# A change to a kernel

A Trainium2 kernel in raw Bass. Each change is traced through the code before it is run; then its result is given, and at the end why.

## The inputs

From the reference program:

~~~python
D_MODEL = 1024
BATCH = 1
SEQ = 512
DEPTH = 1
DEC_BATCH = 1
DEC_SEQ = 32
PAST_LEN = 128
CHUNK = 64
SSM_WIDTH = D_MODEL // 2
SSM_GROUP = 16
SSM_GROUPS = SSM_WIDTH // SSM_GROUP
SSM_STATE = 64
DT_MIN = 1e-3
DT_MAX = 1e-1
POOL_WIDTH = D_MODEL // 2
POOL_WINDOWS = (2, 4, 8, 16)
POOL_GROUPS = len(POOL_WINDOWS)
POOL_GROUP_IN = POOL_WIDTH // POOL_GROUPS
POOL_GROUP_OUT = D_MODEL // POOL_GROUPS
POOL_HIST = max(POOL_WINDOWS) - 1
N_BRANCHES = 2
IN_WIDTH = SSM_WIDTH + POOL_WIDTH + N_BRANCHES * D_MODEL
N_EXPERT_GROUPS = 4
EXPERTS_PER_GROUP = 8
N_EXPERTS = N_EXPERT_GROUPS * EXPERTS_PER_GROUP
TOP_K_INNER = 2
D_EXPERT = D_MODEL // 2
EPS = 1e-6
kernel_name = 'hybrid_s5_pool_hmoe_stream_step'
~~~

The reference program's inputs, by name, type and shape:

~~~text
x_prompt: float32 [1, 512, 1024]
x_sample: float32 [1, 32, 1024]
state_ssm_re: float32 [1, 1, 32, 64]
state_ssm_im: float32 [1, 1, 32, 64]
cache_pool: float32 [1, 1, 15, 512]
g_mix: float32 [1, 1024]
w_in: float32 [1, 1024, 3072]
ssm_a_re: float32 [1, 32, 64]
ssm_a_im: float32 [1, 32, 64]
ssm_log_dt: float32 [1, 32]
ssm_b_re: float32 [1, 32, 64, 16]
ssm_b_im: float32 [1, 32, 64, 16]
ssm_c_re: float32 [1, 32, 16, 64]
ssm_c_im: float32 [1, 32, 16, 64]
ssm_d: float32 [1, 32, 16]
w_glu_a: float32 [1, 512, 1024]
w_glu_b: float32 [1, 512, 1024]
pool_w: float32 [1, 4, 128, 256]
pool_scale: float32 [1, 1024]
w_out: float32 [1, 1024, 1024]
g_ffn: float32 [1, 1024]
w_router_group: float32 [1, 1024, 4]
w_router_expert: float32 [1, 1024, 4, 8]
w_exp_gate: float32 [1, 32, 1024, 512]
w_exp_up: float32 [1, 32, 1024, 512]
w_exp_down: float32 [1, 32, 512, 1024]
g_final: float32 [1024]
~~~

## The kernel

This version passes the check below. Parts that the changes do not touch are left out, as marked.

~~~python
from contextlib import ExitStack
import concourse.bass as bass
from concourse import mybir
ALU = mybir.AluOpType
ACT = mybir.ActivationFunctionType
F32 = mybir.dt.float32
I32 = mybir.dt.int32
X = mybir.AxisListType.X
P = 128
D = 1024
SEQ, DEC = 512, 32
NT = SEQ + DEC
TT = 5
ROWS = [128, 128, 128, 128, 32]
KD = D // P
L = 8
NC = NT // L
PC = SEQ // L
G, N, Q = 32, 64, 16
NJ = G // 2
HIST = 15
# ... lines 22 to 26 left out
EPS = 1e-6
BIG = 3.0e38
MAIN = NE * TILE
NROWS = -(-(MAIN + 2 * NT + TILE) // P) * P
# ... lines 31 to 79 stand in the diff
          ("out3", "dve"), ("x2t2", "act"), ("out4", "dve"), ("x2t3", "act"), ("x2t4", "act"),
          ("lg", "dve"), ("rank", "dve")]
NUM = {name: i for i, (name, _) in enumerate(TASKS)}
def emptied_by(owner, i):
    return sum(1 for _, o in TASKS[:i + 1] if o == owner)
def encoder_step(nc, a, out):
# ... lines 86 to 92 stand in the diff
        kd = nc.dram_tensor("k_taps", (P, 512), F32).ap()
# ... lines 94 to 101 stand in the diff
        def slot(s):
            return at(s * SLOT, SLOT)
        def pair(i):
            return ps[:, 2 * (i % 4):2 * (i % 4) + 2, :]
        ident, tri = misc(M_ID, 128), misc(M_TRI, 128)
        prm = misc(M_PAR, 92)
        hist_t = misc(M_HIST, 60).rearrange("p (g c) -> p g c", g=4)
        powers = misc(M_PW, 288).rearrange("p (r t j) -> p r t j", r=2, t=9)
        a4 = misc(M_A4, 64).rearrange("p (j o i) -> p j o i", j=NJ, o=2)
        ss, rstd = misc(M_SS, TT), misc(M_SS + 8, TT)
# ... lines 112 to 116 left out
        x_tok = at(O_XTOK, TT * D).rearrange("p (i d) -> p i d", i=TT)
        g_b = at(O_GB, D)
        xn_t = at(O_XNT, KD * NT).rearrange("p (k t) -> p k t", k=KD)
        sgs = at(O_SGS, 8 * NT).rearrange("p (m t) -> p m t", m=8)
        sgp = at(O_SGP, 8 * NT).rearrange("p (m t) -> p m t", m=8)
        m_t = at(O_MT, 8 * NT).rearrange("p (m t) -> p m t", m=8)
        u_t = at(O_UT, 4 * NT).rearrange("p (m t) -> p m t", m=4)
        up_t = at(O_UPT, 4 * UPW).rearrange("p (g c) -> p g c", g=4)
        z_t = at(O_Z, 4 * NT).rearrange("p (g t) -> p g t", g=4)
        cpow = [at(O_CPOW + r * NJ * 144, NJ * 144) for r in range(2)]
        usq, v_all = at(O_USQ, G * NC), at(O_V, NJ * 2 * NC)
        v = v_all.rearrange("p (j r c) -> p j r c", j=NJ, r=2)
# ... lines 129 to 159 stand in the diff
        junk1 = at(O_JUNK, D)
        ring = [at(o, SLOT) for o in RING]
        xg = [at(O_XN2 + n * D, D) for n in range(2)]
# ... lines 163 to 167 left out
        def small(*shape):
            words = 1
# ... lines 170 to 194 left out
        counts = small(NE)
        tab_f = small(2, EXTRA, NE)
        rank_mul = small(TT, NE)
# ... lines 198 to 206 stand in the diff
        emptied = {"act": sem("emptied_act"), "dve": sem("emptied_dve")}
        squares, mean_sq, root, xn_ready = sem("squares"), sem("mean_sq"), sem("root"), sem("xn_ready")
        step_dve, step_pool, ss_ready = sem("step_dve"), sem("step_pool"), sem("ss_ready")
        bbd_ready, cpow_ready, s_ready = sem("bbd_ready"), sem("cpow_ready"), sem("s_ready")
        hpad_zero, hpad_ready, scan_step, fin_ready = sem("hpad_zero"), sem("hpad_ready"), sem("scan_step"), sem("fin_ready")
        halo_ready, z_ready = sem("halo_ready"), sem("z_ready")
        gated, merged = sem("gated"), sem("merged")
        squares2, mean2, root2, xn2_ready = sem("squares2"), sem("mean2"), sem("root2"), sem("xn2_ready")
        neg_ready, exp_ready, chosen_ready, rows_ready = sem("neg_ready"), sem("exp_ready"), sem("chosen_ready"), sem("rows_ready")
        scattered, counts_ready = sem("scattered"), sem("counts_ready")
        outs_done = sem("outs_done")
        xg_in = [sem("xg_in0"), sem("xg_in1")]
        w_arr = [sem(f"expert_w_in{n}") for n in range(NS)]
        xt_done, xt_ready = sem("xg_turned"), sem("xg_t_ready")
        gu_done, gu_copied, gu_turned = sem("gate_up_done"), sem("gate_up_copied"), sem("gate_up_turned")
        silu_ready, h_ready, down_done, y_ready = sem("silu_ready"), sem("h_ready"), sem("down_done"), sem("y_ready")
        y_stored = [sem("y_stored0"), sem("y_stored1")]
        ov_x, ov_w, ov_y = sem("overflow_x_in"), sem("overflow_w_in"), sem("overflow_y_stored")
        ov_done = sem("overflow_done")
        gathered = [sem(f"gathered{i}") for i in range(TT)]
        sum_ready, squares3, mean3, root3, final_ready = sem("sum_ready"), sem("squares3"), sem("mean3"), sem("root3"), sem("final_ready")
        def psum_waits(eng, name):
            eng.wait_ge(psum_ready, NUM[name] + 1)
        experts = [a[f"w_exp_{n}"][0].rearrange("e (p k) n -> e p (k n)", p=P) for n in ("gate", "up", "down")]
        def w_slot(s, k):
            return slot(s).rearrange("p (k n) -> p k n", k=k)
# ... lines 233 to 245 left out
                        body(i, e_row, eng.snap(count, min_val=1, max_val=NE * EXTRA + 1))
                        eng.reg_add(count, count, 1)
# ... lines 248 to 277 stand in the diff
            psum_waits(sp, "po7")
            sp.wait_ge(emptied["dve"], emptied_by("dve", NUM["po7"]))
            for l in range(4):
                load(l)
            psum_waits(sp, "out4")
            for l in range(4, 7):
                load(l)
            psum_waits(sp, "lg")
            load(7)
            sp.wait_ge(scattered, 16 * 2 * TT)
            for j in range(2):
                sp.dma_start(xg[j], x_rows[j * P:(j + 1) * P, :]).then_inc(xg_in[j], 16)
            for l in range(NS, 3 * NE):
                e, kind = divmod(l - NS, 3)
                if kind == 2:
                    sp.wait_ge(down_done, e + 1)
                else:
                    sp.wait_ge(gu_done, e + 1)
                load(l)
                if l % 6 == 4 and l // 6 + 1 < NP:
                    j = l // 6 + 1
                    sp.wait_ge(xt_done, j - 1)
                    sp.dma_start(xg[j % 2], x_rows[j * P:(j + 1) * P, :]).then_inc(xg_in[j % 2], 16)
            sp.wait_ge(counts_ready, 1)
            def more(i, row, n):
                sp.wait_ge(ov_done, n)
                sp.dma_start(xg[0][0:TILE], x_rows[bass.ds(row, TILE), :]).then_inc(ov_x, 16)
                for kind in range(3):
                    src = experts[kind][bass.ds(i // EXTRA, 1)].rearrange("o p n -> (o p) n")
                    sp.dma_start(ring[kind], src).then_inc(ov_w, 16)
            overflow(sp, more)
            for i in range(TT):
# ... lines 310 to 316 stand in the diff
            def step(ins):
                done[0] += 1
                ins.then_inc(step_pool, 1)
                pool.wait_ge(step_pool, done[0])
# ... lines 321 to 333 left out
                    pool.memset(inv[:, gi, c:c + 1], 1.0 / min(w, c + 1))
            pool.iota(ebase, pattern=[[TILE, NE]], base=0, channel_multiplier=0,
# ... lines 336 to 342 stand in the diff
            with pool.Fori(MAIN // P, NROWS // P) as n:
                pool.dma_start(y_rows[bass.ds(n * P, P), :], zeros).then_inc(rows_zeroed, 16)
# ... lines 345 to 362 stand in the diff
                src, span, n = up_t[:, gi, :], 1, 0
                while span < w:
# ... lines 365 to 373 left out
                pool.tensor_tensor(z[:, SEQ:NT], z[:, SEQ:NT], up_t[:, gi, 2 * HIST + SEQ:UPW],
                                   ALU.subtract).then_inc(z_ready, 1)
            pool.wait_ge(z_ready, 4)
            for m in range(8):
                pool.wait_ge(emptied["dve"], emptied_by("dve", NUM[f"ga{m}"]))
                pool.tensor_tensor(t1[m % 2], t1[m % 2], sgs[:, m, :], ALU.mult).then_inc(gated, 1)
# ... lines 380 to 386 stand in the diff
                    pool.indirect_dma_start(
                        out=x_rows, out_offset=bass.IndirectOffsetOnAxis(ap=rows_i[:ROWS[i], i, k:k + 1], axis=0),
                        in_=xn2[:ROWS[i], i, :], in_offset=None).then_inc(scattered, 16)
# ... lines 390 to 394 left out
            for par in range(2):
                pool.wait_ge(y_stored[par], 32 * NP)
# ... lines 397 to 413 left out
        def _(act):
            def load(dst, src, s):
                act.dma_start(dst, src).then_inc(s, 16)
            def emptying(ins):
                ins.then_inc(emptied["act"], 1)
            load(g_b, a["g_mix"][0:1].to_broadcast((P, D)), g_in)
            par_dst = [(0, "ssm_a_re"), (16, "ssm_a_im"), (32, "state_ssm_re"), (48, "state_ssm_im")]
            for r, name in par_dst:
                src = a[name][0] if name[:3] == "ssm" else a[name][0, 0]
                load(par_rows[r:r + 16, :], src.rearrange("(j g) n -> j (g n)", g=2), small_in)
            load(dt_rows, a["ssm_log_dt"][0].rearrange("(j g) -> j g", g=2), small_in)
# ... lines 425 to 449 stand in the diff
                src = pair(NUM[f"xt{i}"]).rearrange("p h (k t) -> p (h k) t", k=4)
                emptying(act.activation(xn_t[:, :, i * P:i * P + r], src[:, :, 0:r], ACT.Copy))
            def halves(ap):
                return ap.rearrange("p (h t) -> p h t", h=2)
# ... lines 454 to 488 stand in the diff
                if m >= 2:
# ... lines 490 to 496 stand in the diff
                if i:
                    act.wait_ge(squares2, i)
                act.activation(junk1[:ROWS[i]], x_tok[:ROWS[i], i, :], ACT.Square,
                               accum_out=ss[:ROWS[i], i:i + 1]).then_inc(squares2, 1)
                act.wait_ge(mean2, i + 1)
                act.activation(rstd[:ROWS[i], i:i + 1], ss[:ROWS[i], i:i + 1], ACT.Sqrt).then_inc(root2, 1)
            def x2t(i):
                psum_waits(act, f"x2t{i}")
# ... lines 505 to 518 left out
            def x_out(par, turned):
                act.wait_ge(xt_done, turned)
                act.activation(xg_t[par].rearrange("p (h k) t -> p h (k t)", h=2), ps[:, 0:2, :],
                               ACT.Copy).then_inc(xt_ready, 1)
            def gate_up_out(par, done):
                act.wait_ge(gu_done, done)
                act.activation(gu_rows[par], ps[:, 2 + par, :], ACT.Copy).then_inc(gu_copied, 1)
# ... lines 526 to 556 left out
        def _(dve):
            done = [0]
            def step(ins):
                done[0] += 1
                ins.then_inc(step_dve, 1)
                dve.wait_ge(step_dve, done[0])
# ... lines 563 to 571 left out
            def inverse_root(mean, r):
                tmp = misc(M_SS + 16, TT)[0:r.shape[0], 0:r.shape[1]]
                step(dve.reciprocal(r, r))
                tt(tmp, r, r, ALU.mult)
                tt(tmp, tmp, mean, ALU.mult)
                ts(tmp, tmp, -0.5, ALU.mult, 1.5, ALU.add)
                tt(r, r, tmp, ALU.mult)
            taken = [0]
            def empty(ins, read=False):
                taken[0] += 1
                ins.then_inc(emptied["dve"], 1)
                if read:
                    dve.wait_ge(emptied["dve"], taken[0])
            step(dve.memset(ss, 1.0))
            dve.memset(rstd, 1.0).then_inc(ss_ready, 1)
            dve.wait_ge(small_in, 16 * 8)
# ... lines 588 to 610 stand in the diff
                ts(dst, z, 87.0, ALU.min, -87.0, ALU.max)
                ts(k, dst, 1.4426950408889634, ALU.mult, 12582912.0, ALU.add)
# ... lines 613 to 684 left out
            tt(k_re, k_re, den, ALU.mult)
            tt(k_im, t_b, lr, ALU.mult)
# ... lines 687 to 692 stand in the diff
            cmul(bbar[:, 0], bbar[:, 1], k_re.unsqueeze(2).to_broadcast(wide), k_im.unsqueeze(2).to_broadcast(wide),
                 b_in[:, 0], b_in[:, 1], tmp)
            dve.wait_ge(toep_zero, 1)
# ... lines 696 to 719 left out
            psum_waits(dve, "kt")
            empty(dve.tensor_copy(k_sb, pair(NUM["kt"])[:, 0, :]), read=True)
            for b in range(4):
# ... lines 723 to 729 stand in the diff
                                      pair(NUM[f"uc{r}"])[0:NC].rearrange("c h (g q) -> c h g q", g=G)))
            dve.wait_ge(taps_out, 16)
            for r in range(3):
                psum_waits(dve, f"v{r}")
# ... lines 734 to 751 left out
            with dve.Fori(1, PC) as c:
                prev = v[:, :, :, bass.ds(c - 1, 1)].rearrange("p j r c -> p j (r c)")
                here = v[:, :, :, bass.ds(c, 1)].rearrange("p j r c -> p j (r c)")
                dve.tensor_tensor(scan_tmp, a4, prev.unsqueeze(2).to_broadcast(four), ALU.mult).then_inc(scan_step, 1)
                dve.wait_ge(scan_step, c * 3 - 2)
                dve.tensor_reduce(scan_red, scan_tmp, X, ALU.add).then_inc(scan_step, 1)
                dve.wait_ge(scan_step, c * 3 - 1)
                dve.tensor_tensor(here, here, scan_red, ALU.add).then_inc(scan_step, 1)
                dve.wait_ge(scan_step, c * 3)
            dve.wait_ge(hpad_zero, 1)
            for g in range(2):
                row = slice(64 * g, 64 * g + 64)
                dve.tensor_copy(hpad[row, :, :, g, 1:PC], v[row, :, :, 0:PC - 1]).then_inc(hpad_ready, 1)
                dve.tensor_copy(hpad[row, :, :, g, PC], before_sample()[row]).then_inc(hpad_ready, 1)
                dve.tensor_copy(hpad[row, :, :, g, PC + 1:NC], v[row, :, :, PC:NC - 1]).then_inc(hpad_ready, 1)
# ... lines 767 to 780 stand in the diff
                psum_waits(dve, f"ga{m}")
                dve.wait_ge(emptied["act"], emptied_by("act", NUM[f"gb{m}"]))
# ... lines 783 to 785 left out
                                        ALU.mult))
                psum_waits(dve, f"po{m}")
# ... lines 788 to 793 stand in the diff
                x_i = x_tok[:r, i, :].rearrange("p (h n) -> p h n", h=2)
                empty(dve.tensor_tensor(x_i, pair(NUM[f"out{i}"])[:r], x_i, ALU.add), read=True)
                dve.wait_ge(squares2, i + 1)
                mean, root_i = ss[:r, i:i + 1], rstd[:r, i:i + 1]
                dve.tensor_scalar(mean, mean, 1.0 / D, EPS, ALU.mult, ALU.add).then_inc(mean2, 1)
                dve.wait_ge(mean2, i + 1)
                dve.wait_ge(root2, i + 1)
                inverse_root(mean, root_i)
# ... lines 802 to 808 stand in the diff
            psum_waits(dve, "lg")
            lg_ps = pair(NUM["lg"])[:, 0, 0:TT * 36].rearrange("p (i n) -> p i n", i=TT)
# ... lines 811 to 899 left out
            dve.wait_ge(g_in, 48)
            for i in range(TT):
# ... lines 902 to 909 left out
                mean, root_i = ss[:r, i:i + 1], rstd[:r, i:i + 1]
                dve.tensor_scalar(mean, mean, 1.0 / D, EPS, ALU.mult, ALU.add).then_inc(mean3, 1)
# ... lines 912 to 917 left out
        def _(pe):
            def begin(name):
                i = NUM[name]
                if i >= 4:
                    owner = TASKS[i - 4][1]
                    pe.wait_ge(emptied[owner], emptied_by(owner, i - 4))
                return pair(i)
# ... lines 925 to 941 stand in the diff
                for k in range(KD):
# ... lines 943 to 948 stand in the diff
                for hh in range(2):
                    for k in range(kk):
                        last = pe.matmul(dst[:, hh, 0:HALF], w[:, k, m * P:(m + 1) * P],
# ... lines 952 to 965 stand in the diff
            for j in range(NJ):
                for r in range(2):
# ... lines 968 to 978 left out
            pe.wait_ge(emptied["act"], emptied_by("act", NUM["u3"]))
            for r in range(4):
                dst = begin(f"uc{r}")
                for hh in range(2):
                    for b in range(4):
# ... lines 984 to 989 stand in the diff
                for n in range(8):
# ... lines 991 to 996 stand in the diff
                for n in range(min(6, NJ - 6 * r)):
                    j = 6 * r + n
                    for ri in range(2):
                        for g in range(2):
                            o = (2 * (n % 3) + ri) * NC
                            last = pe.matmul(dst[64 * g:64 * g + 64, n // 3, o:o + NC],
# ... lines 1003 to 1014 stand in the diff
                    j, o = g // 2, dst[0:NC, n // 4, (n % 4) * P:(n % 4 + 1) * P]
                    pe.matmul(o, usq[:, g * NC:(g + 1) * NC], toep[:, g * P:(g + 1) * P], start=True, stop=False)
                    for ri in range(2):
# ... lines 1018 to 1047 stand in the diff
            pe.wait_ge(z_ready, 4)
            for m in range(8):
                project(f"gb{m}", w_b, g_t, m, 4)
                project(f"ga{m}", w_a, g_t, m, 4)
                dst, g = begin(f"po{m}"), m // 2
                for hh in range(2):
# ... lines 1054 to 1060 stand in the diff
                for n, wn in enumerate((w0, w1)):
                    for k in range(8):
# ... lines 1063 to 1076 left out
            pe.wait_ge(emptied["act"], emptied_by("act", NUM["x2t4"]))
            pe.wait_ge(wr_in, 32)
# ... lines 1079 to 1185 left out
~~~

## The check

Each version is built for the chip and then run in the instruction-level simulator with its race detector on. The run must end, and the outputs must be finite and agree with the reference within bounds. A version can fail by a data race, a semaphore race, a deadlock, NaN or inf, wrong values, a read of memory that it has not written, or a refusal by the build. The simulator fills memory that was never written with NaN and refuses most reads of bytes that still belong to an earlier tile. The race detector takes semaphore waits and drains, with what follows from them, as order. Queue order serves between TensorE's matmuls and transposes, except in the row-tile case below; on another engine it does not order a compute instruction's write after an earlier compute instruction's read, whatever the distance. It also counts as data races, when nothing orders them, two engines on one PSUM bank and 32-partition quadrant, reads included; two matmuls from different row tiles of one tiling mode into one bank and quadrant; and two Pool instructions in which different Q7 cores both read or both write the same 16 partitions, the cores being counted from each operand's start partition. A wait on an engine's compute instruction covers its earlier compute instructions. Most reads of SBUF or PSUM bytes last written under another tensor's name are refused, padding included.

## Change 1, to the kernel above

~~~diff
--- before.py
+++ after.py
@@ -31,49 +31,53 @@
 ZEROED = NROWS // P + (NROWS - MAIN) // P
 HALF = NT // 2
 SLOT = 4096
-O_TOEP = 2 * SLOT
-O_SGP = O_TOEP
-O_GT = O_SGP + 8 * NT
-O_POOLW = O_GT + 4 * NT
-O_XTOK = 4 * SLOT
+UPW = HIST + SEQ + HIST + DEC
+O_W = 0
+O_CPOW = 3 * SLOT
+O_D = O_CPOW + 2 * NJ * 9 * Q
+O_F = O_D + 8 * NT
+O_XNT = O_F + SLOT
+O_SGS = O_XNT + KD * NT
+O_XTOK = O_SGS + 8 * NT
 O_GB = O_XTOK + TT * D
 O_MISC = O_GB + D
-O_CPOW = O_MISC + 1728
-O_UPT = O_CPOW
-UPW = HIST + SEQ + HIST + DEC
-O_Z = O_UPT + 4 * UPW
-O_UT = O_CPOW + 2 * NJ * 9 * Q
-O_USQ = O_UT + 4 * NT
+O_USQ = O_MISC + 1728
 O_V = O_USQ + G * NC
-O_WR = O_V + NJ * 2 * NC
-END = O_WR + 8 * 36
-O_XN2 = O_CPOW
+O_UT = O_V + NJ * 2 * NC
+O_Z = O_UT + 4 * UPW
+O_GC = O_Z + 4 * NT
+O_WR = O_GC + 2 * L * P
+O_FIN = O_WR + 8 * 36
+END = O_FIN + P
+O_SGP = O_UC = O_XROW = O_D
+O_JUNK0 = O_D + 2 * D
+O_PROD = O_D + 2 * D
+O_TOEP = O_ST = O_TEMP = O_F
+O_MT = O_XNT
+O_PARROWS = O_SGS
+O_XN2T = O_SGS
+O_SNAT = O_HPAD = O_XTOK
+O_UPT = O_UT
+O_POOLW = O_USQ
+O_GT = O_V
+O_WIN = O_GC
+O_XN2 = O_USQ
 O_JUNK = O_XN2 + TT * D
-O_ROUT = O_JUNK + D
-O_ST = 3 * SLOT
-O_SNAT = END
-O_UC = O_SNAT + SLOT
-O_GC = O_SNAT
-O_HPAD = O_UC
-O_XNT = O_HPAD + NJ * 4 * NC
-O_MT = O_XNT
-O_SGS = O_XNT + KD * NT
-O_XN2T = O_SGS
-FRONT_END = O_SGS + KD * NT
-RING = (2 * SLOT, 3 * SLOT, O_SNAT, O_UC, 0, SLOT, O_MT, O_SGS)
+O_ROUT = O_Z
+RING = (0, SLOT, O_D, O_F, 2 * SLOT, O_CPOW, O_MT, O_XN2T)
 NS = len(RING)
 NP = NE // 2
 M_ID, M_PAR, M_HIST, M_PW, M_A4, M_TMP, M_SS, M_FIN, M_TRI, M_INV, M_MASK, M_EB = (
     0, 128, 228, 288, 576, 640, 1120, 1152, 1280, 1408, 1472, 1504)
 M_ONES = 1600
-TASKS = [("par", "dve")] + [(f"xt{i}", "act") for i in range(TT)]
-TASKS += [(f"u{m}", "act") for m in range(4)] + [(f"gs{m}", "act") for m in range(4)]
-TASKS += [("kt", "dve")] + [(f"st{r}", "act") for r in range(4)]
-TASKS += [(f"uc{r}", "dve") for r in range(4)] + [(f"usq{r}", "act") for r in range(4)]
-TASKS += [(f"v{r}", "dve") for r in range(3)] + [(f"gs{m}", "act") for m in range(4, 8)]
-TASKS += [(f"y{r}", "act") for r in range(4)] + [(f"gt{b}", "dve") for b in range(4)]
-TASKS += [("fin", "dve")] + [(f"up{m}", "act") for m in range(4)] + [("hist", "act")]
-TASKS += [(f"gp{m}", "act") for m in range(8)]
+TASKS = [(f"xt{i}", "act") for i in range(TT)] + [("par", "dve"), ("u0", "act"), ("ct", "dve")]
+TASKS += [(f"u{m}", "act") for m in range(1, 4)] + [(f"gs{m}", "act") for m in range(8)]
+TASKS += [("kt", "dve")] + [(f"st{r}", "act") for r in range(4)] + [(f"uc{r}", "dve") for r in range(4)]
+TASKS += [("up0", "act")] + [(f"usq{r}", "act") for r in range(4)] + [("up1", "act")]
+TASKS += [(f"v{r}", "dve") for r in range(3)] + [("up2", "act"), ("up3", "act")]
+TASKS += [("gp0", "act"), ("hist", "act")] + [(f"gp{m}", "act") for m in range(1, 6)]
+TASKS += [("y0", "act"), ("y1", "act"), ("fin", "dve"), ("gt0", "dve"), ("y2", "act"), ("gt1", "dve"), ("y3", "act"),
+          ("gt2", "dve"), ("gp6", "act"), ("gt3", "dve"), ("gp7", "act")]
 for _m in range(8):
     TASKS += [(f"gb{_m}", "act"), (f"ga{_m}", "dve"), (f"po{_m}", "dve")]
 TASKS += [("out0", "dve"), ("out1", "dve"), ("x2t0", "act"), ("out2", "dve"), ("x2t1", "act"),
@@ -86,7 +90,6 @@
     ctx = ExitStack()
     with ctx:
         arena = ctx.enter_context(nc.sbuf_tensor("arena", [P, END], F32))
-        front = ctx.enter_context(nc.sbuf_tensor("front", [P, FRONT_END - END], F32))
         ps = ctx.enter_context(nc.psum_tensor("ps", [P, 8, 512], F32))
         x_rows = nc.dram_tensor("x_rows", (NROWS, D), F32).ap()
         y_rows = nc.dram_tensor("y_rows", (NROWS, D), F32).ap()
@@ -94,8 +97,6 @@
         def sem(name):
             return ctx.enter_context(nc.semaphore(name))
         def at(offset, words, rows=P, row0=0):
-            if offset >= END:
-                return front[row0:row0 + rows, offset - END:offset - END + words]
             return arena[row0:row0 + rows, offset:offset + words]
         def misc(offset, words, rows=P, row0=0):
             return at(O_MISC + offset, words, rows, row0)
@@ -129,31 +130,31 @@
         s_nat, s_t = at(O_SNAT, 32 * P), at(O_ST, 32 * P)
         toep = at(O_TOEP, G * P)
         uc = at(O_UC, L * 512)
-        gc = at(O_GC, L * 512)
+        gc = [at(O_GC + n * L * P, L * P, NC) for n in range(2)]
         hpad = at(O_HPAD, NJ * 4 * NC).rearrange("p (j r g c) -> p j r g c", j=NJ, r=2, g=2)
         g_t = at(O_GT, 4 * NT).rearrange("p (b t) -> p b t", b=4)
         pool_w = at(O_POOLW, D)
-        par_rows = at(O_UT, 128, 92)
-        dt_rows = at(O_UT + 128, 2, NJ, 64)
+        par_rows = at(O_PARROWS, 128, 92)
+        dt_rows = at(O_PARROWS + 128, 2, NJ, 64)
+        cache_rows = at(O_PARROWS + 256, 512, HIST)
         c_in = at(O_USQ, 512)
         c_t = at(O_USQ + 512, 512).rearrange("p (r j q) -> p r j q", r=2, j=NJ)
         bbd = at(O_USQ + 1024, 1024)
         b_in = at(O_V, 512).rearrange("p (r j q) -> p r j q", r=2, j=NJ)
         bbar = at(O_V + 512, 512).rearrange("p (r j q) -> p r j q", r=2, j=NJ)
         k_sb = at(O_V + 1024, 512)
-        cache_rows = at(O_UT + 256, 512, HIST)
-        prod = at(O_ST, NJ * 144)
-        zeros = at(O_UC, D)
-        xn_row = [at(O_UC + D, D), at(O_UC + 2 * D, D)]
-        junk0 = at(O_UC + 3 * D, D)
-        scan_tmp = at(O_UT, 64).rearrange("p (j o i) -> p j o i", j=NJ, o=2)
-        scan_red = at(O_UT + 64, 32).rearrange("p (j o) -> p j o", j=NJ)
-        sig_b = [at(O_UT + n * NT, NT) for n in range(2)]
-        t1 = [at(O_UT + (2 + n) * NT, NT) for n in range(2)]
-        t2 = [at(O_UT + (4 + n) * NT, NT) for n in range(2)]
-        win = [at(O_UT + 6 * NT + n * UPW, UPW) for n in range(2)]
-        fin_rows = at(O_UT + 8 * NT + 64, 128, 64)
-        hist_rows = at(O_UT + 8 * NT + 256, 2 * 512, HIST)
+        prod = at(O_PROD, NJ * 144)
+        zeros = at(O_Z, D)
+        xn_row = [at(O_XROW, D), at(O_XROW + D, D)]
+        junk0 = at(O_JUNK0, D)
+        scan_tmp = misc(M_TMP, 64).rearrange("p (j o i) -> p j o i", j=NJ, o=2)
+        scan_red = misc(M_TMP + 64, 32).rearrange("p (j o) -> p j o", j=NJ)
+        sig_b = [at(O_TEMP + n * NT, NT) for n in range(2)]
+        t1 = [at(O_TEMP + (2 + n) * NT, NT) for n in range(2)]
+        t2 = [at(O_TEMP + (4 + n) * NT, NT) for n in range(2)]
+        win = [at(O_WIN + n * UPW, UPW) for n in range(2)]
+        fin_rows = at(O_FIN, P, 64)
+        hist_rows = at(O_GB, 2 * 512, HIST)
         w_r = at(O_WR, 8 * 36).rearrange("p (k n) -> p k n", k=KD)
         xn2 = at(O_XN2, TT * D).rearrange("p (i d) -> p i d", i=TT)
         xn2_t = at(O_XN2T, KD * NT).rearrange("p (k t) -> p k t", k=KD)
@@ -198,9 +199,11 @@
         e_neg = small(TT)
         table = small(2 * NE * EXTRA + 8)[0:1].bitcast(I32)
         y_sb = [small(F) for _ in range(2)]
-        x_in, small_in, b_loaded, c_loaded = sem("x_in"), sem("small_in"), sem("b_loaded"), sem("c_loaded")
+        x_in = [sem(f"x_in{i}") for i in range(TT)]
+        x_again, hist_out = sem("x_again"), sem("hist_out")
+        small_in, b_loaded, c_loaded = sem("small_in"), sem("b_loaded"), sem("c_loaded")
         dt_ready = sem("dt_ready")
-        g_in, w_stream, pw_in, wr_in = sem("g_in"), [sem("w_stream0"), sem("w_stream1")], sem("pool_w_in"), sem("router_w_in")
+        g_in, w_stream, pw_in, wr_in = sem("g_in"), [sem(f"w_stream{n}") for n in range(4)], sem("pool_w_in"), sem("router_w_in")
         consts, zero_ready, rows_zeroed = sem("consts"), sem("zero_ready"), sem("rows_zeroed")
         toep_zero, taps_ready, taps_out, toep_in = sem("toep_zero"), sem("taps_ready"), sem("taps_out"), sem("toep_in")
         psum_ready = sem("psum_ready")
@@ -248,30 +251,52 @@
         block = ctx.enter_context(nc.Block())
         @block.sync
         def _(sp):
-            for i in range(TT):
-                src = a["x_prompt"][0, i * P:(i + 1) * P] if i < 4 else a["x_sample"][0]
-                sp.dma_start(x_tok[:ROWS[i], i, :], src).then_inc(x_in, 16)
+            def x_rows_in(i):
+                return a["x_prompt"][0, i * P:(i + 1) * P] if i < 4 else a["x_sample"][0]
+            for i in range(TT):
+                sp.dma_start(x_tok[:ROWS[i], i, :], x_rows_in(i)).then_inc(x_in[i], 16)
             w_in = a["w_in"][0].rearrange("(k p) (b n) -> b p k n", p=P, b=6)
             glu = [a[n][0].rearrange("(k p) n -> p k n", p=P) for n in ("w_glu_a", "w_glu_b")]
             w_out = a["w_out"][0].rearrange("(k p) (b n) -> b p k n", p=P, b=2)
             stream = [(w_in[0], 8, "u3"), (w_in[2], 8, "gs3"), (w_in[3], 8, "gs7"), (w_in[1], 8, "up3"),
-                      (w_in[4], 8, "gp3"), (w_in[5], 8, "gp7"), (glu[0], 4, "ga7"), (glu[1], 4, "gb7"),
-                      (w_out[0], 8, None), (w_out[1], 8, None)]
-            for b, (src, k, _) in enumerate(stream):
-                if b >= 2:
-                    psum_waits(sp, stream[b - 2][2])
-                if b == 7:
-                    sp.dma_start(pool_w.rearrange("p (g n) -> p g n", g=4),
-                                 a["pool_w"][0].rearrange("g p n -> p g n")).then_inc(pw_in, 16)
-                sp.dma_start(w_slot(b % 2, k), src).then_inc(w_stream[b % 2], 16)
-                if b == 5:
-                    sp.wait_ge(emptied["dve"], emptied_by("dve", NUM["fin"]))
-                    for n, name in enumerate(("re_p", "im_p", "re_s", "im_s")):
-                        sp.dma_start(out[name].rearrange("a b (j g) n -> (a b j) (g n)", g=2),
-                                     fin_rows[16 * n:16 * n + 16, :]).then_inc(outs_done, 16)
+                      (w_in[4], 8, "gp3"), (w_in[5], 8, "gp7"), (glu[0], 4, "ga7"), (glu[1], 4, "gb7"), (w_out[0], 8, None)]
+            def stream_in(b):
+                src, k, _ = stream[b]
+                sp.dma_start(w_slot(b % 3, k), src).then_inc(w_stream[b % 3], 16)
+            stream_in(0)
+            for r, name in enumerate(("ssm_c_re", "ssm_c_im")):
+                src = a[name][0].rearrange("(h j g) q n -> g h j q n", h=2, g=2)
+                dst = c_in.rearrange("p (r h g n) -> p r h g n", r=2, h=2, g=2)
+                for hh in range(2):
+                    for g in range(2):
+                        sp.dma_start(dst[:, r, hh, g, :], src[g, hh]).then_inc(c_loaded, 16)
+            stream_in(1)
+            for r, name in enumerate(("ssm_b_re", "ssm_b_im")):
+                sp.dma_start(b_in[:, r], a[name][0].rearrange("(j g) n q -> (g n) j q", g=2)).then_inc(b_loaded, 16)
+            stream_in(2)
+            sp.dma_start(w_r[:, :, 0:4], a["w_router_group"][0].rearrange("(k p) n -> p k n", p=P)).then_inc(wr_in, 16)
+            sp.dma_start(w_r[:, :, 4:36],
+                         a["w_router_expert"][0].rearrange("(k p) g e -> p k (g e)", p=P)).then_inc(wr_in, 16)
+            for b in (3, 4, 5, 6):
+                psum_waits(sp, stream[b - 3][2])
+                stream_in(b)
             sp.wait_ge(emptied["act"], emptied_by("act", NUM["hist"]))
             for n, name in enumerate(("hist_p", "hist_s")):
-                sp.dma_start(out[name][0, 0], hist_rows[:, n * 512:n * 512 + 512]).then_inc(outs_done, 16)
+                sp.dma_start(out[name][0, 0], hist_rows[:, n * 512:n * 512 + 512]).then_inc(hist_out, 16)
+            psum_waits(sp, stream[4][2])
+            stream_in(7)
+            psum_waits(sp, "y3")
+            sp.dma_start(pool_w.rearrange("p (g n) -> p g n", g=4),
+                         a["pool_w"][0].rearrange("g p n -> p g n")).then_inc(pw_in, 16)
+            for i in range(TT):
+                sp.dma_start(x_tok[:ROWS[i], i, :], x_rows_in(i)).then_inc(x_again, 16)
+            sp.dma_start(at(O_CPOW, SLOT).rearrange("p (k n) -> p k n", k=8), w_out[1]).then_inc(w_stream[3], 16)
+            psum_waits(sp, "gp7")
+            stream_in(8)
+            sp.wait_ge(emptied["dve"], emptied_by("dve", NUM["fin"]))
+            for n, name in enumerate(("re_p", "im_p", "re_s", "im_s")):
+                sp.dma_start(out[name].rearrange("a b (j g) n -> (a b j) (g n)", g=2),
+                             fin_rows[16 * n:16 * n + 16, :]).then_inc(outs_done, 16)
             def load(l):
                 sp.dma_start(ring[l % NS], experts[l % 3][l // 3]).then_inc(w_arr[l % NS], 16)
             sp.wait_ge(merged, 8)
@@ -310,7 +335,8 @@
                 sp.wait_ge(final_ready, i + 1)
                 dst = out["y_prompt"][0, i * P:(i + 1) * P] if i < 4 else out["y_sample"][0]
                 sp.dma_start(dst, xn2[:ROWS[i], i, :]).then_inc(outs_done, 16)
-            sp.wait_ge(outs_done, 16 * (4 + 2 + TT))
+            sp.wait_ge(hist_out, 32)
+            sp.wait_ge(outs_done, 16 * (4 + TT))
         @block.gpsimd
         def _(pool):
             done = [0]
@@ -336,7 +362,6 @@
                       allow_small_or_imprecise_dtypes=True).then_inc(consts, 1)
             pool.memset(zeros, 0.0).then_inc(zero_ready, 1)
             pool.memset(bbd, 0.0).then_inc(toep_zero, 1)
-            pool.memset(toep, 0.0).then_inc(toep_zero, 1)
             pool.wait_ge(zero_ready, 1)
             with pool.Fori(0, NROWS // P) as n:
                 pool.dma_start(x_rows[bass.ds(n * P, P), :], zeros).then_inc(rows_zeroed, 16)
@@ -345,18 +370,20 @@
             pool.wait_ge(taps_ready, 4)
             pool.dma_start(kd, k_sb).then_inc(taps_out, 16)
             pool.wait_ge(taps_out, 16)
+            psum_waits(pool, "v2")
+            pool.memset(toep, 0.0).then_inc(toep_zero, 1)
             pool.wait_ge(toep_zero, 2)
             taps = kd.rearrange("(g q) (b n) -> q b g n", q=Q, b=4)
             for s in range(L):
                 dst = toep[16 * s:16 * s + 16].rearrange("q (b g n) -> q b g n", b=4, g=8)
                 for b in range(4):
                     pool.dma_start(dst[:, b, :, 16 * s:P], taps[:, b, :, 0:P - 16 * s]).then_inc(toep_in, 16)
-            psum_waits(pool, "usq3")
+            psum_waits(pool, "st3")
             pool.memset(at(O_HPAD, NJ * 4 * NC), 0.0).then_inc(hpad_zero, 1)
-            psum_waits(pool, "y3")
+            psum_waits(pool, "uc3")
             pool.memset(up_t[:, :, 0:HIST], 0.0).then_inc(halo_ready, 1)
             pool.tensor_copy(up_t[:, :, HIST + SEQ:2 * HIST + SEQ], hist_t).then_inc(halo_ready, 1)
-            psum_waits(pool, "fin")
+            pool.wait_ge(rows_zeroed, 16 * ZEROED)
             for gi, w in enumerate(WINDOWS):
                 pool.wait_ge(emptied["act"], emptied_by("act", NUM[f"up{gi}"]))
                 pool.wait_ge(halo_ready, 2)
@@ -380,7 +407,6 @@
                 pool.wait_ge(gated, m + 1)
                 pool.wait_ge(emptied["dve"], emptied_by("dve", NUM[f"po{m}"]))
                 pool.tensor_tensor(m_t[:, m, :], t1[m % 2], t2[m % 2], ALU.add).then_inc(merged, 1)
-            pool.wait_ge(rows_zeroed, 16 * ZEROED)
             pool.wait_ge(rows_ready, 1)
             for i in range(TT):
                 for k in range(2):
@@ -425,25 +451,20 @@
             load(par_rows[80:84, :], a["ssm_d"][0].rearrange("(b g) q -> b (g q)", b=4), small_in)
             load(par_rows[84:92, :], a["pool_scale"][0].rearrange("(m p) -> m p", p=P), small_in)
             load(cache_rows, a["cache_pool"][0, 0], small_in)
-            for r, name in enumerate(("ssm_b_re", "ssm_b_im")):
-                load(b_in[:, r], a[name][0].rearrange("(j g) n q -> (g n) j q", g=2), b_loaded)
-            for r, name in enumerate(("ssm_c_re", "ssm_c_im")):
-                src = a[name][0].rearrange("(h j g) q n -> g h j q n", h=2, g=2)
-                dst = c_in.rearrange("p (r h g n) -> p r h g n", r=2, h=2, g=2)
-                for hh in range(2):
-                    for g in range(2):
-                        load(dst[:, r, hh, g, :], src[g, hh], c_loaded)
-            load(w_r[:, :, 0:4], a["w_router_group"][0].rearrange("(k p) n -> p k n", p=P), wr_in)
-            load(w_r[:, :, 4:36], a["w_router_expert"][0].rearrange("(k p) g e -> p k (g e)", p=P), wr_in)
             act.wait_ge(ss_ready, 1)
-            act.wait_ge(x_in, 16 * TT)
-            for i in range(TT):
+            act.activation(misc(M_SS + 24, 1), rstd[:, 0:1], ACT.Sqrt)
+            def square(i):
+                act.wait_ge(x_in[i], 16)
                 if i:
                     act.wait_ge(squares, i)
                 act.activation(junk0[:ROWS[i]], x_tok[:ROWS[i], i, :], ACT.Square,
                                accum_out=ss[:ROWS[i], i:i + 1]).then_inc(squares, 1)
-            act.wait_ge(mean_sq, 1)
-            act.activation(rstd, ss, ACT.Sqrt).then_inc(root, 1)
+            square(0)
+            for i in range(TT):
+                if i + 1 < TT:
+                    square(i + 1)
+                act.wait_ge(mean_sq, i + 1)
+                act.activation(rstd[:ROWS[i], i:i + 1], ss[:ROWS[i], i:i + 1], ACT.Sqrt).then_inc(root, 1)
             for i in range(TT):
                 psum_waits(act, f"xt{i}")
                 r = ROWS[i]
@@ -454,35 +475,43 @@
             def evacuate(name, dst, func):
                 psum_waits(act, name)
                 emptying(act.activation(halves(dst), pair(NUM[name])[:, :, 0:HALF], func))
+            def up_out(m):
+                psum_waits(act, f"up{m}")
+                src = pair(NUM[f"up{m}"])
+                act.activation(up_t[:, m, HIST:HIST + HALF], src[:, 0, 0:HALF], ACT.Copy)
+                act.activation(up_t[:, m, HIST + HALF:HIST + SEQ], src[:, 1, 0:SEQ - HALF], ACT.Copy)
+                emptying(act.activation(up_t[:, m, 2 * HIST + SEQ:UPW], src[:, 1, SEQ - HALF:HALF], ACT.Copy))
+            def y_out(r):
+                psum_waits(act, f"y{r}")
+                if r >= 2:
+                    psum_waits(act, f"gt{r - 2}")
+                dst = gc[r % 2].rearrange("c (t g q) -> c g t q", t=L, g=8)
+                src = pair(NUM[f"y{r}"])[0:NC].rearrange("c h (g t q) -> c (h g) t q", g=4, t=L)
+                emptying(act.activation(dst, src, ACT.Gelu_apprx_tanh))
             for m in range(4):
                 evacuate(f"u{m}", u_t[:, m, :], ACT.Copy)
-            for m in range(4):
+            for m in range(8):
                 evacuate(f"gs{m}", sgs[:, m, :], ACT.Sigmoid)
             for r in range(4):
                 psum_waits(act, f"st{r}")
                 emptying(act.activation(s_t[:, r * 1024:(r + 1) * 1024].rearrange("p (h n) -> p h n", h=2),
                                         pair(NUM[f"st{r}"]), ACT.Copy))
+            up_out(0)
             for r in range(4):
                 psum_waits(act, f"usq{r}")
                 emptying(act.activation(usq[:, r * 8 * NC:(r + 1) * 8 * NC].rearrange("p (h n) -> p h n", h=2),
                                         pair(NUM[f"usq{r}"])[:, :, 0:4 * NC], ACT.Copy))
-            for m in range(4, 8):
-                evacuate(f"gs{m}", sgs[:, m, :], ACT.Sigmoid)
-            for r in range(4):
-                psum_waits(act, f"y{r}")
-                dst = gc[0:NC].rearrange("c (t b g q) -> c b g t q", t=L, b=4, g=8)[:, r]
-                src = pair(NUM[f"y{r}"])[0:NC].rearrange("c h (g t q) -> c (h g) t q", g=4, t=L)
-                emptying(act.activation(dst, src, ACT.Gelu_apprx_tanh))
-            for m in range(4):
-                psum_waits(act, f"up{m}")
-                src = pair(NUM[f"up{m}"])
-                act.activation(up_t[:, m, HIST:HIST + HALF], src[:, 0, 0:HALF], ACT.Copy)
-                act.activation(up_t[:, m, HIST + HALF:HIST + SEQ], src[:, 1, 0:SEQ - HALF], ACT.Copy)
-                emptying(act.activation(up_t[:, m, 2 * HIST + SEQ:UPW], src[:, 1, SEQ - HALF:HALF], ACT.Copy))
+            for m in range(1, 4):
+                up_out(m)
+            evacuate("gp0", sgp[:, 0, :], ACT.Sigmoid)
             psum_waits(act, "hist")
             emptying(act.activation(hist_rows.rearrange("p (s n) -> p s n", s=2), pair(NUM["hist"])[0:HIST], ACT.Copy))
-            psum_waits(act, "gt3")
-            for m in range(8):
+            for m in range(1, 6):
+                evacuate(f"gp{m}", sgp[:, m, :], ACT.Sigmoid)
+            act.wait_ge(z_ready, 4)
+            for r in range(4):
+                y_out(r)
+            for m in range(6, 8):
                 evacuate(f"gp{m}", sgp[:, m, :], ACT.Sigmoid)
             for m in range(8):
                 psum_waits(act, f"gb{m}")
@@ -490,7 +519,7 @@
                     act.wait_ge(emptied["dve"], emptied_by("dve", NUM[f"ga{m - 2}"]))
                 act.activation(halves(sig_b[m % 2]), pair(NUM[f"gb{m}"])[:, :, 0:HALF], ACT.Sigmoid)\
                     .then_inc(emptied["act"], 1)
-            act.wait_ge(xn_ready, TT)
+            act.wait_ge(hist_out, 32)
             load(g_b, a["g_ffn"][0:1].to_broadcast((P, D)), g_in)
             def norm2(i):
                 act.wait_ge(emptied["dve"], emptied_by("dve", NUM[f"out{i}"]))
@@ -588,23 +617,23 @@
             for g in range(2):
                 dve.tensor_copy(par_rows[64:80, g * N:(g + 1) * N],
                                 dt_rows[:, g:g + 1].to_broadcast((NJ, N))).then_inc(dt_ready, 1)
-            dve.wait_ge(squares, TT)
-            dve.tensor_scalar(ss, ss, 1.0 / D, EPS, ALU.mult, ALU.add).then_inc(mean_sq, 1)
-            dve.wait_ge(mean_sq, 1)
-            dve.wait_ge(root, 1)
-            inverse_root(ss, rstd)
             dve.wait_ge(g_in, 16)
             for i in range(TT):
+                r = ROWS[i]
+                mean, root_i = ss[:r, i:i + 1], rstd[:r, i:i + 1]
+                dve.wait_ge(squares, i + 1)
+                dve.tensor_scalar(mean, mean, 1.0 / D, EPS, ALU.mult, ALU.add).then_inc(mean_sq, 1)
+                dve.wait_ge(mean_sq, i + 1)
+                dve.wait_ge(root, i + 1)
+                inverse_root(mean, root_i)
                 if i >= 2:
                     psum_waits(dve, f"xt{i - 2}")
-                r = ROWS[i]
-                dve.scalar_tensor_tensor(out=xn_row[i % 2][:r], in0=x_tok[:r, i, :], scalar=rstd[:r, i:i + 1],
+                dve.scalar_tensor_tensor(out=xn_row[i % 2][:r], in0=x_tok[:r, i, :], scalar=root_i,
                                          in1=g_b[:r], op0=ALU.mult, op1=ALU.mult).then_inc(xn_ready, 1)
             psum_waits(dve, "par")
             pp = pair(NUM["par"])
             step(dve.tensor_copy(prm, pp[:, 0, 0:92]))
-            step(dve.tensor_copy(hist_t.rearrange("p g c -> p (g c)"), pp[:, 0, 128:188]))
-            empty(dve.tensor_copy(c_t.rearrange("p r j q -> p (r j q)"), pp[:, 1, :]), read=True)
+            empty(dve.tensor_copy(hist_t.rearrange("p g c -> p (g c)"), pp[:, 0, 128:188]), read=True)
             col = lambda n: misc(M_TMP + 16 * n, 16)
             a_re, a_im, log_dt, d_col = prm[:, 0:16], prm[:, 16:32], prm[:, 64:80], prm[:, 80:84]
             def exp(dst, z, k, r, ki):
@@ -687,6 +716,8 @@
             tt(s1, num, a_im, ALU.mult)
             tt(k_im, k_im, s1, ALU.subtract)
             tt(k_im, k_im, den, ALU.mult)
+            psum_waits(dve, "ct")
+            empty(dve.tensor_copy(c_t.rearrange("p r j q -> p (r j q)"), pair(NUM["ct"])[:, 0, :]), read=True)
             dve.wait_ge(b_loaded, 32)
             wide = (P, NJ, Q)
             tmp = prod[:, 0:256].rearrange("p (j q) -> p j q", j=NJ)
@@ -723,7 +754,6 @@
                 lag0 = k_sb[:, b * P:b * P + Q]
                 dve.scalar_tensor_tensor(out=lag0, in0=diag16, scalar=d_col[:, b:b + 1], in1=lag0,
                                          op0=ALU.mult, op1=ALU.add).then_inc(taps_ready, 1)
-            dve.wait_ge(rows_zeroed, 16 * ZEROED)
             for r in range(4):
                 psum_waits(dve, f"uc{r}")
                 empty(dve.tensor_copy(uc[0:NC].rearrange("c (g s q) -> c s g q", s=L, g=G)[:, 2 * r:2 * r + 2],
@@ -767,14 +797,14 @@
             fc = fin_cols.rearrange("p (s r j) -> p s j r", s=2, r=2)
             dve.tensor_copy(fc[:, 0], v[:, :, :, PC - 1]).then_inc(fin_ready, 1)
             dve.tensor_copy(fc[:, 1], v[:, :, :, NC - 1]).then_inc(fin_ready, 1)
+            psum_waits(dve, "fin")
+            empty(dve.tensor_copy(fin_rows, pair(NUM["fin"])[0:64, 0, 0:P]))
             for b in range(4):
                 psum_waits(dve, f"gt{b}")
                 dst = g_t[:, b, :].rearrange("p (c t) -> p t c", t=L)
                 src = pair(NUM[f"gt{b}"])
                 dve.tensor_copy(dst[:, 0:4], src[:, 0, 0:4 * NC].rearrange("p (t c) -> p t c", t=4))
                 empty(dve.tensor_copy(dst[:, 4:8], src[:, 1, 0:4 * NC].rearrange("p (t c) -> p t c", t=4)))
-            psum_waits(dve, "fin")
-            empty(dve.tensor_copy(fin_rows, pair(NUM["fin"])[0:64, 0, 0:P]))
             def halves(ap):
                 return ap.rearrange("p (h t) -> p h t", h=2)
             for m in range(8):
@@ -788,6 +818,7 @@
                 empty(dve.scalar_tensor_tensor(out=halves(t2[m % 2]), in0=pair(NUM[f"po{m}"])[:, :, 0:HALF],
                                                scalar=prm[:, 84 + m:85 + m], in1=halves(sgp[:, m, :]),
                                                op0=ALU.mult, op1=ALU.mult))
+            dve.wait_ge(x_again, 16 * TT)
             for i in range(TT):
                 psum_waits(dve, f"out{i}")
                 r = ROWS[i]
@@ -802,7 +833,6 @@
                 dve.wait_ge(g_in, 32)
                 dve.scalar_tensor_tensor(out=xn2[:r, i, :], in0=x_tok[:r, i, :], scalar=root_i, in1=g_b[:r],
                                          op0=ALU.mult, op1=ALU.mult).then_inc(xn2_ready, 1)
-            dve.wait_ge(outs_done, 16 * 6)
             step(dve.memset(logits, 0.0))
             step(dve.tensor_copy(prefer, misc(M_EB, 8)))
             ts(prefer, prefer, -1.0 / TILE, ALU.mult, float(EI), ALU.add)
@@ -925,17 +955,6 @@
             def end(ins):
                 ins.then_inc(psum_ready, 1)
             pe.wait_ge(consts, 1)
-            pe.wait_ge(small_in, 16 * 8)
-            pe.wait_ge(dt_ready, 2)
-            pe.wait_ge(c_loaded, 16 * 8)
-            dst = begin("par")
-            pe.transpose(dst[:, 0, 0:92], par_rows, ident[0:92, 0:92])
-            for g in range(4):
-                pe.transpose(dst[:, 0, 128 + 15 * g:143 + 15 * g], cache_rows[:, g * P:(g + 1) * P],
-                             ident[0:HIST, 0:HIST])
-            for n in range(4):
-                last = pe.transpose(dst[:, 1, n * P:(n + 1) * P], c_in[:, n * P:(n + 1) * P], ident)
-            end(last)
             for i in range(TT):
                 dst, r = begin(f"xt{i}"), ROWS[i]
                 pe.wait_ge(xn_ready, i + 1)
@@ -943,6 +962,14 @@
                     last = pe.transpose(dst[:, k // 4, (k % 4) * P:(k % 4) * P + r],
                                         xn_row[i % 2][:r, k * P:(k + 1) * P], ident[0:r, 0:r])
                 end(last)
+            pe.wait_ge(small_in, 16 * 8)
+            pe.wait_ge(dt_ready, 2)
+            dst = begin("par")
+            pe.transpose(dst[:, 0, 0:92], par_rows, ident[0:92, 0:92])
+            for g in range(4):
+                last = pe.transpose(dst[:, 0, 128 + 15 * g:143 + 15 * g], cache_rows[:, g * P:(g + 1) * P],
+                                    ident[0:HIST, 0:HIST])
+            end(last)
             pe.wait_ge(emptied["act"], emptied_by("act", NUM["xt4"]))
             def project(name, w, rhs, m, kk):
                 dst = begin(name)
@@ -952,14 +979,21 @@
                                          rhs[:, k, hh * HALF:(hh + 1) * HALF], start=(k == 0), stop=(k == kk - 1))
                 end(last)
             def arrived(b):
-                pe.wait_ge(w_stream[b % 2], 16 * (b // 2 + 1))
-                return w_slot(b % 2, 4 if b in (6, 7) else 8)
+                pe.wait_ge(w_stream[b % 3], 16 * (b // 3 + 1))
+                return w_slot(b % 3, 4 if b in (6, 7) else 8)
             w = arrived(0)
-            for m in range(4):
+            project("u0", w, xn_t, 0, KD)
+            pe.wait_ge(c_loaded, 16 * 8)
+            dst = begin("ct")
+            for n in range(4):
+                last = pe.transpose(dst[:, 0, n * P:(n + 1) * P], c_in[:, n * P:(n + 1) * P], ident)
+            end(last)
+            for m in range(1, 4):
                 project(f"u{m}", w, xn_t, m, KD)
-            w = arrived(1)
-            for m in range(4):
-                project(f"gs{m}", w, xn_t, m, KD)
+            for b in (1, 2):
+                w = arrived(b)
+                for m in range(4):
+                    project(f"gs{m + 4 * (b - 1)}", w, xn_t, m, KD)
             dst = begin("kt")
             pe.wait_ge(bbd_ready, 4)
             pe.wait_ge(cpow_ready, 1)
@@ -984,6 +1018,8 @@
                         frames = u_t[:, b, :].rearrange("p (c s) -> p s c", s=L)[:, 2 * r + hh, :]
                         last = pe.transpose(dst[0:NC, hh, b * P:(b + 1) * P], frames, ident)
                 end(last)
+            w_up = arrived(3)
+            project("up0", w_up, xn_t, 0, KD)
             pe.wait_ge(emptied["dve"], emptied_by("dve", NUM["uc3"]))
             for r in range(4):
                 dst = begin(f"usq{r}")
@@ -991,6 +1027,7 @@
                     last = pe.transpose(dst[:, n // 4, (n % 4) * NC:(n % 4 + 1) * NC], uc[0:NC, (8 * r + n) * P:(8 * r + n + 1) * P],
                                         ident[0:NC, 0:NC])
                 end(last)
+            project("up1", w_up, xn_t, 1, KD)
             pe.wait_ge(emptied["act"], emptied_by("act", NUM["usq3"]))
             for r in range(3):
                 dst = begin(f"v{r}")
@@ -1003,12 +1040,22 @@
                                              s_t[:, (2 * j + ri) * P + 64 * g:(2 * j + ri) * P + 64 * g + 64],
                                              usq[:, (2 * j + g) * NC:(2 * j + g + 1) * NC], start=True, stop=True)
                 end(last)
-            w = arrived(2)
-            for m in range(4):
-                project(f"gs{m + 4}", w, xn_t, m, KD)
-            pe.wait_ge(toep_in, 16 * L * 4)
-            pe.wait_ge(hpad_ready, 6)
-            for r in range(4):
+            for m in range(2, 4):
+                project(f"up{m}", w_up, xn_t, m, KD)
+            w = arrived(4)
+            project("gp0", w, xn_t, 0, KD)
+            dst = begin("hist")
+            pe.wait_ge(emptied["act"], emptied_by("act", NUM["up3"]))
+            for n, c in enumerate((SEQ, UPW - HIST)):
+                for g in range(4):
+                    last = pe.transpose(dst[0:HIST, n, g * P:(g + 1) * P], up_t[:, g, c:c + HIST], ident)
+            end(last)
+            for m in range(1, 4):
+                project(f"gp{m}", w, xn_t, m, KD)
+            w_gp = arrived(5)
+            for m in range(4, 6):
+                project(f"gp{m}", w_gp, xn_t, m - 4, KD)
+            def y_block(r):
                 dst = begin(f"y{r}")
                 for n in range(8):
                     g = 8 * r + n
@@ -1018,30 +1065,28 @@
                         last = pe.matmul(o, hpad[:, j, ri, g % 2, :], cpow[ri][:, j * 144 + Q:j * 144 + Q + P],
                                          start=False, stop=(ri == 1))
                 end(last)
-            for b in range(4):
+            def g_block(b):
                 dst = begin(f"gt{b}")
-                if b == 0:
-                    pe.wait_ge(emptied["act"], emptied_by("act", NUM["y3"]))
+                pe.wait_ge(emptied["act"], emptied_by("act", NUM[f"y{b}"]))
                 for t in range(L):
                     last = pe.transpose(dst[:, t // 4, (t % 4) * NC:(t % 4 + 1) * NC],
-                                        gc[0:NC, t * 512 + b * P:t * 512 + (b + 1) * P], ident[0:NC, 0:NC])
+                                        gc[b % 2][:, t * P:(t + 1) * P], ident[0:NC, 0:NC])
                 end(last)
+            pe.wait_ge(toep_in, 16 * L * 4)
+            pe.wait_ge(hpad_ready, 6)
+            y_block(0)
+            y_block(1)
             dst = begin("fin")
             pe.wait_ge(fin_ready, 2)
             end(pe.transpose(dst[0:64, 0, 0:P], fin_cols, ident))
-            w = arrived(3)
-            for m in range(4):
-                project(f"up{m}", w, xn_t, m, KD)
-            dst = begin("hist")
-            pe.wait_ge(emptied["act"], emptied_by("act", NUM["up3"]))
-            for n, c in enumerate((SEQ, UPW - HIST)):
-                for g in range(4):
-                    last = pe.transpose(dst[0:HIST, n, g * P:(g + 1) * P], up_t[:, g, c:c + HIST], ident)
-            end(last)
-            for b in (4, 5):
-                w = arrived(b)
-                for m in range(4):
-                    project(f"gp{m + 4 * (b - 4)}", w, xn_t, m, KD)
+            g_block(0)
+            y_block(2)
+            g_block(1)
+            y_block(3)
+            g_block(2)
+            project("gp6", w_gp, xn_t, 2, KD)
+            g_block(3)
+            project("gp7", w_gp, xn_t, 3, KD)
             w_a, w_b = arrived(6), arrived(7)
             pe.wait_ge(emptied["dve"], emptied_by("dve", NUM["gt3"]))
             pe.wait_ge(pw_in, 16)
@@ -1054,7 +1099,9 @@
                     last = pe.matmul(dst[:, hh, 0:HALF], pool_w[:, g * 256 + (m % 2) * P:g * 256 + (m % 2) * P + P],
                                      z_t[:, g, hh * HALF:(hh + 1) * HALF], start=True, stop=True)
                 end(last)
-            w0, w1 = arrived(8), arrived(9)
+            w0 = arrived(8)
+            pe.wait_ge(w_stream[3], 16)
+            w1 = at(O_CPOW, SLOT).rearrange("p (k n) -> p k n", k=8)
             pe.wait_ge(merged, 8)
             def out_proj(i):
                 dst, r = begin(f"out{i}"), ROWS[i]
~~~

### Trace

**Step 1. Hunks in order.**
- Layout constants: one arena, new overlays, RING, TASKS reordered with a new "ct".
- `front` is removed, and `at` simplified.
- Views: `gc` becomes two [68, 1024] buffers. `scan_tmp` moves to M_TMP, `zeros` to O_Z, `hist_rows` to O_GB, `win` to O_GC.
- Semaphores: `x_in[i]`, `x_again`, `hist_out`, four `w_stream`.
- SP: three weight slots, the c/b/router loads, a reload of x, w_out[1] into O_CPOW.
- Pool: toep memset after v2; hpad, halo and z waits moved.
- ACT: per-tile norm, a warm-up Sqrt, `up_out`, `y_out`, a wait on `hist_out`.
- DVE: per-tile norm, `ct` copy, fin before gt, two waits dropped, one on `x_again` added.
- PE: order matched to TASKS.

**Step 2. Space.** With Q=16, NT=544, NC=68, UPW=574, in words: O_CPOW 12288, O_D 16896, O_F 21248, O_XNT 25344, O_SGS 29696, O_XTOK 34048, O_GB 39168, O_MISC 40192, O_USQ 41920, O_V 44096, O_UT 46272, O_Z 48568, O_GC 50744, O_WR 52792, O_FIN 53080, END 53208. That is 212832 bytes. The Trainium skill's SBUF page gives about 208 KiB usable, so next to nothing remains. The old total was 52832 words. The sum fits on printed lines; any builder constants are not printed. `small` starts at O_Z with 4224 words up to O_WR where it had 4992; its total is in omitted lines and cannot be formed.

**Step 3. Task order.** Does each owner empty in TASKS order? ACT: xt0-4, u0-3, gs0-7, st, up0, usq, up1-3, gp0, hist, gp1-5, y0-3, gp6-7. DVE: par, ct, kt, uc, v, fin, gt0-3. PE ends in the list's order, with gt and y interleaved y0, y1, fin, gt0, y2, gt1, y3, gt2, gp6, gt3, gp7. All three agree, so `NUM` and `emptied_by` counts hold.

**Step 4. Norm at the start: can it stall?** ACT issues square(0), square(1), waits `mean_sq` 1, Sqrt 0. DVE waits `squares` 1, then `root` 1. At i=2 DVE needs psum xt0, which needs `consts` 1, xn_ready 1 and a free pair. At i=4, xt4 needs xt0 emptied by ACT, but ACT leaves its loop on `mean_sq` 5, which DVE posts before anything depending on xt4. No cycle.
The warm-up reads `rstd[:, 0:1]`, and ACT later writes that column. Is that write after a read unordered? DVE's `wait_ge(squares, 1)` covers the earlier ACT read, and ACT then waits on `mean_sq`. Ordered. M_SS+24 is clear of ss, rstd and tmp (+16 to +20).

**Step 5. Overlays of O_XTOK.** s_nat lands on x_tok: DVE writes it past `psum_waits(dve, "par")`, and PE reached par after xn_ready 5; ACT's reads are covered by squares 5. hpad lands on s_nat: Pool has `psum_waits(pool, "st3")`, when the transposes have read it. The x reload lands on hpad: SP waits y3, its last reader. DVE then has `wait_ge(x_again, 16 * TT)` before the out adds.

**Step 6. O_D.** xn_row is 16896–18944, junk0 and prod start at 18944, so prod never meets a row still being transposed; squares 5 protects junk0. uc goes over these after kt. gp0 writes sgp over uc: PE issues gp0 after usq3, so its completion covers those reads.

**Step 7. O_F.** s_t, then toep, then temps. The toep memset follows `psum_waits(pool, "v2")`, the last reader of s_t; the DMAs follow `toep_zero` 2. sig_b is written after gb0, behind y3. DVE's `toep_zero` 1 can now only be met by the bbd memset, which is what it needs.

**Step 8. O_UT, O_Z, O_GC.** up_t overlays u_t: could the halo memset or up_out hit live frames? Halo waits uc3, and up0 is issued after uc3. up_t ends at 48568, exactly O_Z. zeros is read by DMAs until `rows_zeroed`; Pool waits the full ZEROED count before its z loop, which also replaces the later wait before the scatter. win shares O_GC with gc: `act.wait_ge(z_ready, 4)` stands before y_out(0), covering Pool's earlier win reads.

**Step 9. gc halves.** r=0,1 fill both halves; r=2 waits gt0 and r=3 waits gt1. PE order puts gt0 before y2 and gt1 before y3, so nothing locks. Indices: dst `(t g q)` has 8·8·16=1024, and g_block reads column t·128, the 128 channels of block b. Values match the old layout. gt0 waits y0 emptied, and y0 waits z, which needs up3, all earlier in ACT order.

**Step 10. O_V and O_USQ.** g_t lands on v, so DVE must have finished reading v. The fin copy now comes first: PE waits `fin_ready` 2, DVE waits psum fin. y2 and y3 then read hpad, usq, toep and cpow, none in O_V. pool_w lands on usq after y3. xn2 spans 41920–47040 and junk1 ends at 48064; these follow out0, behind po7 and ga7.

**Step 11. SP stream.** Slots b%3: b=3 waits u3, 4 gs3, 5 gs7, 6 up3, 7 gp3, 8 gp7; each names the last reader of its slot. `arrived` waits 16, 32, 48 correspondingly. w_out[1] takes 12288–16384 after y3, cpow's last reader. Ring loads 0–3 follow po7 and merged; slot 2 and O_CPOW wait for out4.

**Step 12. Remaining.** hist_rows over g_b: PE's hist follows xn_ready 5; ACT reloads g_b only after `hist_out` 32. fin_rows has its own words, so dropping `outs_done` 16·6 uncovers nothing printed. scan_tmp in M_TMP follows DVE's stepped temporaries; whether omitted lines still need one there is unseen. ct: c_t is copied from bank 0, 512 words, after eight c loads; gs0 waits for it to be emptied. sgp reads at po0 follow gb0 emptied, which covers gp7.

**Step 13. Weighing.** No printed line gives a race, cycle or stale read. Riskiest is gc over win, closed by `act.wait_ge(z_ready, 4)`. Left over are the thin margin, the unseen extent of `small` and, from step 12, the unseen use of M_TMP. The forecast is a pass.

Verdict before the run: it passes the check (chance of passing: 75 in 100).

### Result

The version passed the check. It also gave the right result on a Trainium2 chip.

## Why change 1 passed

A near version read memory that it had not written, or went out of bounds:

~~~text
RuntimeError: Attempt to read data for sbuf tensor arena (id: 6) accessed memory that's uninitialized
~~~

From that version to this one:

~~~diff
--- before.py
+++ after.py
@@ -453,5 +453,5 @@
             load(cache_rows, a["cache_pool"][0, 0], small_in)
             act.wait_ge(ss_ready, 1)
-            act.activation(misc(M_SS + 24, 1), misc(M_SS + 16, 1), ACT.Sqrt)
+            act.activation(misc(M_SS + 24, 1), rstd[:, 0:1], ACT.Sqrt)
             def square(i):
                 act.wait_ge(x_in[i], 16)
~~~

The easiest place to break is the warm-up that the change adds before the first norm: `act.activation(misc(M_SS + 24, 1), rstd[:, 0:1], ACT.Sqrt)`. It runs before any statistic exists, so its input must already hold written bytes. DVE issues `dve.memset(rstd, 1.0).then_inc(ss_ready, 1)`, which fills all five columns on every partition, and ACT stands behind `act.wait_ge(ss_ready, 1)`. The read is therefore both written and ordered.

The near version read `misc(M_SS + 16, 1)` instead. The printed writer of those words is `tmp` in `inverse_root`, first reached after `dve.wait_ge(root, i + 1)`, and `root` rises only at ACT's later Sqrt. On ACT's queue the warm-up comes first, so the words are still empty. The message names tensor `arena` and uninitialized memory, without the instruction; the one differing line makes this read the cause.

The rule is the checker's: most reads of memory never written are refused, this activation's among them. The result of the warm-up is used by no printed line.

The trace in hindsight. The forecast was right. Step 4 reaches the deciding line: it orders the later writes of `rstd` after the warm-up read and places `tmp` at +16 to +20, but it never names the `dve.memset(rstd, 1.0)` that fills the operand first. The real risk is thus only half closed, and step 13 calls gc over win the riskiest instead. The sums recount: 53208 words, 212832 bytes, within the about 208 KiB. Steps 2 and 12 leave the extent of `small` and the use of M_TMP to omitted lines; step 5's writer of s_nat is omitted too. The result settles that these gave no fault in the check.

To carry over. When a change adds an early warm-up instruction whose result is discarded, find the write of its input operand and the wait that orders the read after it. For most such reads, an activation's like this one among them, a scratch column that is filled only later is not a valid input in the check.
